# A change to a kernel

A Trainium2 kernel in Tile for eight cores. Each change is traced through the code before it is run; then its result is given, and at the end why.

## The inputs

From the reference program:

~~~python
D_MODEL = 1024
BATCH = 1
SEQ = 1024
DEPTH = 1
CONV_CH = D_MODEL // 2
CONV_K = 3
N_HEADS = 8
HEAD_DIM = (D_MODEL // 2) // N_HEADS
N_KV_HEADS = 2
GQA = N_HEADS // N_KV_HEADS
N_BRANCH = 3
CMP_BLOCK = 32
CMP_STRIDE = 16
CMP_HIDDEN = 256
SEL_BLOCK = 64
SEL_TOP = 16
WINDOW = 512
Q_BLOCK = 128
D_FF = ((8 * D_MODEL // 3 + 255) // 256) * 256
NORM_EPS = 1e-6
kernel_name = "hymba_conv_nsa_alibi_block"
_drawn_inputs = setup_float32
def setup_float32(seed: int = 0) -> dict:
    key = jax.random.key(0)
    ks = jax.random.split(key, 20)
    nrm = jax.random.normal
    d_in = sum(_proj_sizes())
    f = jnp.float32
    return {
        "x": nrm(ks[0], (BATCH, SEQ, D_MODEL), f),
        "norm1_g": 1.0 + 0.1 * nrm(ks[1], (DEPTH, D_MODEL), f),
        "w_in": nrm(ks[2], (DEPTH, D_MODEL, d_in), f) * D_MODEL ** -0.5,
        "conv_w": nrm(ks[3], (DEPTH, CONV_K, CONV_CH), f) * CONV_K ** -0.5,
        "k_cmp_pos": 0.1 * nrm(ks[4], (DEPTH, CMP_BLOCK, HEAD_DIM), f),
        "k_cmp_w1": nrm(ks[5], (DEPTH, CMP_BLOCK * HEAD_DIM, CMP_HIDDEN), f) * (CMP_BLOCK * HEAD_DIM) ** -0.5,
        "k_cmp_w2": nrm(ks[6], (DEPTH, CMP_HIDDEN, HEAD_DIM), f) * CMP_HIDDEN ** -0.5,
        "v_cmp_pos": 0.1 * nrm(ks[7], (DEPTH, CMP_BLOCK, HEAD_DIM), f),
        "v_cmp_w1": nrm(ks[8], (DEPTH, CMP_BLOCK * HEAD_DIM, CMP_HIDDEN), f) * (CMP_BLOCK * HEAD_DIM) ** -0.5,
        "v_cmp_w2": nrm(ks[9], (DEPTH, CMP_HIDDEN, HEAD_DIM), f) * CMP_HIDDEN ** -0.5,
        "gn_conv_g": 1.0 + 0.1 * nrm(ks[10], (DEPTH, CONV_CH), f),
        "gn_nsa_g": 1.0 + 0.1 * nrm(ks[11], (DEPTH, N_HEADS * HEAD_DIM), f),
        "w_out": nrm(ks[12], (DEPTH, CONV_CH + N_HEADS * HEAD_DIM, D_MODEL), f) * (CONV_CH + N_HEADS * HEAD_DIM) ** -0.5,
        "norm2_g": 1.0 + 0.1 * nrm(ks[13], (DEPTH, D_MODEL), f),
        "w_gate": nrm(ks[14], (DEPTH, D_MODEL, D_FF), f) * D_MODEL ** -0.5,
        "w_up": nrm(ks[15], (DEPTH, D_MODEL, D_FF), f) * D_MODEL ** -0.5,
        "w_down": nrm(ks[16], (DEPTH, D_FF, D_MODEL), f) * D_FF ** -0.5,
        "norm_f_g": 1.0 + 0.1 * nrm(ks[17], (D_MODEL,), f),
    }
def setup_float32(seed=0):
    import zlib
    import numpy as np
    out = dict(_drawn_inputs(seed))
    spreads = {}
    factors = {'k_cmp_pos': 8.0}
    for name, (base, spread) in spreads.items():
        noise = np.random.default_rng([zlib.crc32(name.encode()), seed]).standard_normal(out[name].shape)
        drawn = base * np.exp(spread * noise) if base else spread * noise
        out[name] = __import__('jax').numpy.asarray(drawn.astype(out[name].dtype))
    for name, factor in factors.items():
        out[name] = (out[name] * factor).astype(out[name].dtype)
    return out
def setup_inputs():
    return {k: jnp.asarray(v).astype(jnp.bfloat16) for k, v in setup_float32(0).items()}
~~~

## The kernel

This version passes the check below. Parts that the changes do not touch are left out, as marked.

~~~python
import numpy as np
import ml_dtypes
import concourse.bass as bass
from concourse import mybir
from concourse.libnrt import PhysicalAddress
from concourse.masks import make_identity
from concourse.replica_groups import get_dma_mask_from_physical, logical_to_physical_core_id
AF = mybir.ActivationFunctionType
ALU = mybir.AluOpType
AX = mybir.AxisListType
BF = mybir.dt.bfloat16
F32 = mybir.dt.float32
GROUPS = [list(range(8))]
NEG = -1e30
GC = 0.7978845608028654
EPS = 1e-6
def input_shard_spec():
    return {
        "k_cmp_w1": (None, None, ("core_a", "core_b", "hbm")),
        "v_cmp_w1": (None, None, ("core_a", "core_b", "hbm")),
        "w_gate": (None, None, "hbm"),
        "w_up": (None, None, "hbm"),
        "w_down": (None, "hbm", None),
    }
def _to(arm, r):
    base = arm.logical - arm.logical % 8
    phys = logical_to_physical_core_id(base + r, arm.node_id_4)
    mask = get_dma_mask_from_physical(arm.pa.phys, phys)
    return dict(pid=PhysicalAddress.from_phys(phys).pnc, routing_id=arm.pa.rid, dma_engine_mask=mask)
def _landed(arm, senders):
    base = arm.logical - arm.logical % 8
    to = logical_to_physical_core_id(base + arm.logical % 8, arm.node_id_4)
    return sum(bin(get_dma_mask_from_physical(logical_to_physical_core_id(base + r, arm.node_id_4), to)).count("1")
               for r in senders)
def _tables():
    j = np.arange(1024)
    kc = np.stack([np.ones(1024), 32.0 * (j // 32), j % 32, np.ones(1024), np.ones(1024)])
# ... lines 38 to 49 left out
    masks = np.concatenate([mu, mu.T, mw, mw.T, mcq], axis=1)
    hm = np.ones((8, 2))
    hm[0] = 0.0
    c = lambda v: np.ascontiguousarray(v).astype(ml_dtypes.bfloat16)
    return c(kc), c(qc), c(kcc), c(masks), c(mc.T), np.ascontiguousarray(hm).astype(np.float32)
def kernel(tc, ins, outs):
# ... lines 56 to 58 left out
    t_kc = nc.inline_tensor(kc_np, name="t_kc")
    t_qc = nc.inline_tensor(qc_np, name="t_qc")
    t_kcc = nc.inline_tensor(kcc_np, name="t_kcc")
    t_masks = nc.inline_tensor(masks_np, name="t_masks")
    t_mct = nc.inline_tensor(mct_np, name="t_mct")
    t_hm = nc.inline_tensor(hm_np, name="t_hm")
    w_in = ins["w_in"][0].rearrange("(k p) c -> p k c", p=128)
    w_out = ins["w_out"][0].rearrange("(k p) c -> p k c", p=128)
    w_gate = ins["w_gate"][0].rearrange("(k p) c -> p k c", p=128)
    w_up = ins["w_up"][0].rearrange("(k p) c -> p k c", p=128)
    w_down = ins["w_down"][0].rearrange("(k p) c -> p k c", p=128)
    with tc.sbuf_pool(name="sb", bufs=1) as sb, tc.sbuf_pool(name="wk", bufs=2) as wk, \
            tc.psum_pool(name="pp", bufs=2) as pp:
        def ps_a(name, dt=F32, shape=None):
            return pp.tile(shape or [128, 512], dt, name=name, tag="pa", bufs=3)
        def ps_b(name, dt=F32, shape=None):
            return pp.tile(shape or [128, 512], dt, name=name, tag="pb", bufs=2)
        def ps_o(name, dt=F32, shape=None):
            return pp.tile(shape or [128, 512], dt, name=name, tag="po", bufs=1)
        def sml(name, dt=F32, shape=None):
            return pp.tile(shape or [128, 512], dt, name=name, tag="sml", bufs=1)
        def mid(name, dt=F32, shape=None):
            return pp.tile(shape or [128, 512], dt, name=name, tag="mid", bufs=1)
        def wslot(name, tag, shape=None):
            return sb.tile(shape or [128, 8, 512], BF, name=name, tag=tag)
        pid = nc.sync.partition_id()
        def hold(dma, on):
            tc.add_manual_dep(dma.ins, on.ins.name, mybir.DependencyInfo(mybir.DependencyClass.Sync, mybir.DependencyReason.DATA), reason="exchange first")
        x_sb = sb.tile([128, 1024], BF, name="x_sb", tag="t8")
        nc.sync.dma_start(out=x_sb[:], in_=ins["x"][0, bass.ds(pid * 128, 128), :])
        xh = sb.tile([2, 1024], BF, name="xh", tag="t2")
        hoff = nc.sync.snap((pid * 128 + 1022) % 1024)
        nc.sync.dma_start(out=xh[:], in_=ins["x"][0, bass.ds(hoff, 2), :])
        vecs = sb.tile([68, 128], BF, name="vecs")
        nc.scalar.dma_start(out=vecs[0:8, :], in_=ins["norm1_g"].rearrange("o (r f) -> (o r) f", f=128))
        nc.scalar.dma_start(out=vecs[8:16, :], in_=ins["norm2_g"].rearrange("o (r f) -> (o r) f", f=128))
        nc.scalar.dma_start(out=vecs[16:20, :], in_=ins["gn_conv_g"].rearrange("o (r f) -> (o r) f", f=128))
        nc.scalar.dma_start(out=vecs[20:24, :], in_=ins["gn_nsa_g"].rearrange("o (r f) -> (o r) f", f=128))
        nc.scalar.dma_start(out=vecs[24:36, :], in_=ins["conv_w"].rearrange("o k (r f) -> (o k r) f", f=128))
        nc.scalar.dma_start(out=vecs[36:52, :], in_=ins["k_cmp_pos"].rearrange("o (r a) d -> (o r) (a d)", a=2))
        nc.scalar.dma_start(out=vecs[52:68, :], in_=ins["v_cmp_pos"].rearrange("o (r a) d -> (o r) (a d)", a=2))
        hm = sb.tile([2, 1], F32, name="hm")
        nc.sync.dma_start(out=hm[:], in_=t_hm[bass.ds(pid, 1), :].rearrange("o t -> t o"))
        w1 = {}
        wkv = sb.tile([128, 8, 792], BF, name="wkv", tag="B")
        wq = wslot("wq", "A")
        for half in range(2):
            nc.sync.dma_start(out=wkv[:, half * 4:half * 4 + 4], in_=w_in[:, half * 4:half * 4 + 4, 2048:2840])
        for half in range(2):
            nc.sync.dma_start(out=wq[:, half * 4:half * 4 + 4], in_=w_in[:, half * 4:half * 4 + 4, 1536:2048])
        for kind in ("k", "v"):
            w1[kind] = sb.tile([128, 16, 32], BF, name="w1" + kind)
            nc.sync.dma_start(out=w1[kind][:], in_=ins[kind + "_cmp_w1"][0].rearrange("(j p) c -> p j c", p=128))
        qas = {b: sb.tile([69, 1024], BF, name="qa" + b) for b in "swc"}
        kas = {b: sb.tile([69, 1024], BF, name="ka" + b) for b in "sw"}
        kac = sb.tile([69, 63], BF, name="kac")
        for b in "swc":
            nc.sync.dma_start(out=qas[b][65:69, :], in_=t_qc[bass.ds(pid, 1)].rearrange("o r t -> (o r) t"))
            nc.gpsimd.memset(qas[b][64:65, :], 0.0)
        for b in "sw":
            nc.sync.dma_start(out=kas[b][64:69, :], in_=t_kc[:, :])
        nc.sync.dma_start(out=kac[64:69, :], in_=t_kcc[:, :])
        masks = sb.tile([128, 1016], BF, name="masks")
        nc.sync.dma_start(out=masks[:], in_=t_masks[:, :])
        mU, mUT, mW, mWT = (masks[:, i * 128:(i + 1) * 128] for i in range(4))
        mC = masks[:, 512:1016]
        mCT = sb.tile([63, 1024], BF, name="mCT")
        nc.sync.dma_start(out=mCT[:], in_=t_mct[:, :])
        w2 = {}
        for kind in ("k", "v"):
            w2[kind] = sb.tile([32, 8, 64], BF, name="w2" + kind)
            nc.sync.dma_start(out=w2[kind][:], in_=ins[kind + "_cmp_w2"][0].rearrange("(r p) c -> p r c", p=32))
        idt = sb.tile([128, 128], BF, name="idt")
        make_identity(nc, idt[:])
        pv = sml("pv", BF, [128, 68])
        nc.tensor.transpose(pv[:], vecs[:], idt[0:68, 0:68])
        vT = sb.tile([128, 68], F32, name="vT")
        nc.vector.tensor_copy(vT[:], pv[:])
        posT = sb.tile([128, 32], BF, name="posT")
        nc.vector.tensor_copy(posT[:], pv[:, 36:68])
        g1T, g2T, gcT, gnT, cwT = vT[:, 0:8], vT[:, 8:16], vT[:, 16:20], vT[:, 20:24], vT[:, 24:36]
        eps_m = sb.tile([128, 1], F32, name="eps_m")
        nc.vector.memset(eps_m[:], -0.5)
        def rstd(ss, n, width, name):
            ms = sb.tile([n, 1], F32, name=name + "_ms")
            nc.gpsimd.tensor_scalar(ms[:], ss, 1.0 / width, EPS, op0=ALU.mult, op1=ALU.add)
            r = sb.tile([n, 1], F32, name=name + "_r")
            nc.gpsimd.tensor_tensor(r[:], ms[:], eps_m[0:n], op=ALU.pow)
            return r
        junk = sb.tile([128, 1024], BF, name="junk")
        ss1 = sb.tile([128, 1], F32, name="ss1")
        nc.scalar.activation(junk[:], x_sb[:], AF.Square, accum_out=ss1[:])
        r1 = rstd(ss1[:], 128, 1024, "n1")
        ssh = sb.tile([2, 1], F32, name="ssh")
        nc.scalar.activation(junk[0:2], xh[:], AF.Square, accum_out=ssh[:])
        rh = rstd(ssh[:], 2, 1024, "nh")
        rhm = sb.tile([2, 1], F32, name="rhm")
        nc.gpsimd.tensor_tensor(rhm[:], rh[:], hm[:], op=ALU.mult)
        u = sb.tile([128, 1024], BF, name="u", tag="t3")
        nc.vector.tensor_scalar(u[:], x_sb[:], r1[:], None, op0=ALU.mult)
        uh = sb.tile([2, 1024], BF, name="uh", tag="t1")
        nc.vector.tensor_scalar(uh[:], xh[:], rhm[:], None, op0=ALU.mult)
        uT = sb.tile([128, 8, 130], BF, name="uT")
        ptr = ps_a("ptr", BF, [128, 8, 128])
        for k in range(8):
            nc.tensor.transpose(ptr[:, k], u[:, k * 128:(k + 1) * 128], idt[:])
        pth = sml("pth", BF, [128, 8, 2])
        for k in range(8):
            nc.tensor.transpose(pth[:, k], uh[:, k * 128:(k + 1) * 128], idt[0:2, 0:2])
        for hf in range(2):
            ks = slice(hf * 4, hf * 4 + 4)
            nc.vector.tensor_tensor(uT[:, ks, 2:130], ptr[:, ks], g1T[:, ks].unsqueeze(2).to_broadcast([128, 4, 128]), op=ALU.mult)
        nc.vector.tensor_tensor(uT[:, :, 0:2], pth[:], g1T.unsqueeze(2).to_broadcast([128, 8, 2]), op=ALU.mult)
        cb = sb.tile([32, 2], F32, name="cb")
        for ki, kind in enumerate(("k", "v")):
            pb = sml("pb", F32, [32, 1])
            for j in range(16):
                nc.tensor.matmul(pb[:], w1[kind][:, j], posT[:, ki * 16 + j:ki * 16 + j + 1], start=j == 0, stop=j == 15)
            nc.vector.tensor_copy(cb[:, ki:ki + 1], pb[:])
        xoff = [256, 512, 0, 128]
        cx = sb.tile([128, 4, 64], BF, name="cx")
        kx1 = sb.tile([64, 2, 2, 128], BF, name="kx1")
        qx = sb.tile([64, 8, 128], BF, name="qx", tag="t6")
        kx = sb.tile([64, 8, 2, 128], BF, name="kx", tag="t4")
        vx = sb.tile([128, 8, 134], BF, name="vx", tag="t7")
        nc.gpsimd.memset(vx[:], 1.0)
        rhs = lambda k: uT[:, k, 2:130]
        for a in range(4):
            pk = ps_a("pk", F32, [128, 128])
            for k in range(8):
                nc.tensor.matmul(pk[:], wkv[:, k, xoff[a]:xoff[a] + 128], rhs(k), start=k == 0, stop=k == 7)
            for h in range(2):
                hs = slice(h * 64, h * 64 + 64)
                if a < 2:
                    nc.scalar.copy(kx1[:, h, a], pk[hs])
                else:
                    ev = pk[hs].rearrange("p (t e) -> p e t", e=2)
                    nc.vector.tensor_copy(cx[0:64, (a - 2) * 2 + h], ev[:, 0])
                    nc.vector.tensor_copy(cx[64:128, (a - 2) * 2 + h], ev[:, 1])
        ck = sb.tile([128, 4, 8, 64], BF, name="ck", tag="t5")
        ckr = sb.tile([128, 8, 256], BF, name="ckr", tag="t9")
        with tc.collective(replica_groups=GROUPS, shared_outs=[ckr[:]], sems=1, stream="c") as cc:
            (s0,) = cc.sems
            cc.remote_dma_broadcast_einops(ckr[:], cx[:].rearrange("p a t -> p (a t)"), remote_sem=s0, repeat="R p f -> S p R f")
            cc.wait_inc(s0, 16, acquire=[ckr[:]])
        for a in range(4):
            nc.gpsimd.tensor_copy(ck[:, a], ckr[:, :, a * 64:a * 64 + 64])
        for h in range(2):
            nc.gpsimd.tensor_copy(kx[:, 4 * h:4 * h + 4], kx1[:, h].unsqueeze(1).to_broadcast([64, 4, 2, 128]))
        pvn = ps_b("pvn", F32, [128, 512])
        for k in range(8):
            nc.tensor.matmul(pvn[:, 0:128], rhs(k), wkv[:, k, 384:512], start=k == 0, stop=k == 7)
        for k in range(8):
            nc.tensor.matmul(pvn[:, 128:280], rhs(k), wkv[:, k, 640:792], start=k == 0, stop=k == 7)
        for h in range(2):
            for b in range(2):
                nc.vector.tensor_copy(vx[:, 4 * h:4 * h + 4, b * 65:b * 65 + 64],
                                      pvn[:, b * 128 + h * 64:b * 128 + h * 64 + 64].unsqueeze(1).to_broadcast([128, 4, 64]))
        sg = sb.tile([128, 24], F32, name="sg")
        nc.scalar.activation(sg[:], pvn[:, 256:280], AF.Tanh, scale=0.5)
        nc.vector.tensor_scalar(vx[:, :, 130:133], sg[:].rearrange("p (s b) -> p s b", b=3), 0.5, 0.5, op0=ALU.mult, op1=ALU.add)
        for hq in range(2):
            pq = ps_b("pq", F32, [64, 4, 128])
            for s in range(4):
                hd = hq * 4 + s
                for k in range(8):
                    nc.tensor.matmul(pq[:, s], wq[:, k, hd * 64:hd * 64 + 64], rhs(k), start=k == 0, stop=k == 7)
            nc.scalar.activation(qx[:, hq * 4:hq * 4 + 4], pq[:], AF.Copy, scale=0.125)
        vr = sb.tile([128, 8, 134], BF, name="vr")
        rt = lambda ap: ap.rearrange("p (r t) -> p r t", t=128)
        with tc.collective(replica_groups=GROUPS, shared_outs=[vr[:], qas["s"][:], kas["s"][:], kas["w"][:]], sems=4, stream="a") as cc:
            s0, s1, s2, s3 = cc.sems
            P2P = "R p S f -> S p R f"
            cc.remote_dma_broadcast_einops(rt(kas["s"][0:64, :]), kx[:, :, 0], remote_sem=s0, rearrange=P2P)
            cc.remote_dma_broadcast_einops(rt(kas["w"][0:64, :]), kx[:, :, 1], remote_sem=s1, rearrange=P2P)
            cc.remote_dma_broadcast_einops(vr[:], vx[:], remote_sem=s2, rearrange=P2P)
            cc.remote_dma_broadcast_einops(rt(qas["s"][0:64, :]), qx[:], remote_sem=s3, rearrange=P2P)
            cc.wait_inc(s0, 16, acquire=[kas["s"][:]])
            cc.wait_inc(s1, 16, acquire=[kas["w"][:]])
            cc.wait_inc(s2, 16, acquire=[vr[:]])
            cc.wait_inc(s3, 16, acquire=[qas["s"][:]])
        xq = nc.vector.tensor_copy(qas["w"][0:64, :], qas["s"][0:64, :])
        nc.gpsimd.tensor_copy(qas["c"][0:64, :], qas["s"][0:64, :])
        hsb = sb.tile([32, 2, 2, 63], BF, name="hsb")
        ckf = ck[:].rearrange("p a r t -> p a (r t)")
        for ki, kind in enumerate(("k", "v")):
            ph = sml("ph", F32, [32, 2, 63])
            for j in range(16):
                nc.tensor.matmul(ph[:], w1[kind][:, j], ckf[:, ki * 2:ki * 2 + 2, j:j + 497:8], start=j == 0, stop=j == 15)
            hv = wk.tile([32, 2, 63], F32, name="hv")
            nc.scalar.activation(hv[:], ph[:], AF.Identity, bias=cb[:, ki:ki + 1])
            h2 = wk.tile([32, 2, 63], F32, name="h2")
            nc.gpsimd.tensor_tensor(h2[:], hv[:], hv[:], op=ALU.mult)
            h3 = wk.tile([32, 2, 63], F32, name="h3")
            nc.gpsimd.tensor_scalar(h3[:], h2[:], 0.044715, 1.0, op0=ALU.mult, op1=ALU.add)
            h4 = wk.tile([32, 2, 63], F32, name="h4")
            nc.gpsimd.tensor_tensor(h4[:], h3[:], hv[:], op=ALU.mult)
            h5 = wk.tile([32, 2, 63], F32, name="h5")
            nc.scalar.activation(h5[:], h4[:], AF.Tanh, scale=GC)
            nc.vector.scalar_tensor_tensor(hsb[:, :, ki], h5[:], 1.0, hv[:], op0=ALU.add, op1=ALU.mult)
        hx = sb.tile([32, 8, 126], BF, name="hx")
        for h in range(2):
            nc.gpsimd.tensor_copy(hx[:, 4 * h:4 * h + 4], hsb[:, h].rearrange("p k n -> p (k n)").unsqueeze(1).to_broadcast([32, 4, 126]))
        hr = sb.tile([32, 8, 126], BF, name="hr")
# ... lines 263 to 266 left out
        vac = sb.tile([63, 65], BF, name="vac")
# ... lines 268 to 271 left out
        hrx = nc.vector.tensor_scalar(kac[0:64, :], pkc[:], 0.5, None, op0=ALU.mult)
# ... lines 273 to 276 left out
        o_x = sb.tile([128, 2, 8, 64], BF, name="o_x", tag="t6")
        o_acc = sb.tile([128, 8, 64], F32, name="o_acc", tag="t2")
        gcol = {"s": 131, "w": 132, "c": 130}
        vcol = {"s": 0, "w": 65}
        def add_group(i0, b, po, mode):
            isl = slice(i0, i0 + 4)
            rec = wk.tile([128, 4], F32, name="rec", bufs=4)
            if b == "c":
                den = wk.tile([128, 4], F32, name="den", bufs=2)
# ... lines 286 to 289 left out
            cf = wk.tile([128, 4], F32, name="cf", bufs=4)
# ... lines 291 to 294 left out
            else:
                tmp = wk.tile([128, 4, 64], F32, name="tmp", bufs=2)
# ... lines 297 to 299 left out
                else:
                    for e in range(2):
                        for t in range(2):
                            nc.vector.tensor_tensor(o_x[:, t, i0 + e:i0 + 4:2], tmp[:, t::2], o_acc[:, i0 + t:i0 + 4:2], op=ALU.add)
        def put_max(b, i, nm):
            pr = sml("pr", F32, [65, 128])
            nc.tensor.matmul(pr[64:65, :], nm, idt[:], start=True, stop=True)
            nc.scalar.copy(qas[b][64:65, i * 128:(i + 1) * 128], pr[64:65, :])
        def keys(b, i):
            return list(range(0 if b == "s" else max(0, i - 4), i + 1))
        maxes = {}
        probs = {}
        def stage_a(b, i):
# ... lines 313 to 316 left out
            nm = wk.tile([128, 1], BF, name="nm", bufs=6)
            part = wk.tile([128, 2], F32, name="part", bufs=4) if nch > 1 else None
# ... lines 319 to 337 left out
        def stage_b(b, i):
# ... lines 339 to 341 left out
            pe = wk.tile([128, 1024], BF, name="pe", tag="b2", bufs=6)
            probs[b, i] = pe
            for c in range(0, len(js), 4):
                jc = js[c:c + 4]
                pt = ps_b("pt")
                for jj, j in enumerate(jc):
                    em = mUT if j == i else (mWT if (b == "w" and j == i - 4) else None)
                    dst = pt[:, jj * 128:(jj + 1) * 128]
                    nc.tensor.matmul(dst, kas[b][:, j * 128:(j + 1) * 128], qt, start=True, stop=em is None)
                    if em is not None:
                        nc.tensor.matmul(dst, idt[:], em, start=False, stop=True)
                nc.scalar.activation(pe[:, c * 128:(c + len(jc)) * 128], pt[:, 0:len(jc) * 128], AF.Exp)
        def stage_c(b, i, po):
            js = keys(b, i)
            pe = probs[b, i]
            for jj, j in enumerate(js):
                nc.tensor.matmul(po[:, i % 4], pe[:, jj * 128:(jj + 1) * 128], vr[:, j, vcol[b]:vcol[b] + 65],
                                 start=jj == 0, stop=jj == len(js) - 1)
        wc = {}
        for ci, nm_ in enumerate(("cc", "ch", "cb")):
            wc[nm_] = wslot("w" + nm_, "CDE"[ci])
            c0 = {"cb": 0, "cc": 512, "ch": 1024}[nm_]
            d_ = nc.sync.dma_start(out=wc[nm_][:], in_=w_in[:, :, c0:c0 + 512])
            hold(d_, xq if ci < 2 else hrx)
        woc = wslot("woc", "F", [128, 4, 1024])
        nc.sync.dma_start(out=woc[:], in_=w_out[:, 0:4])
        won = wslot("won", "G", [128, 4, 1024])
        nc.sync.dma_start(out=won[:], in_=w_out[:, 4:8])
        x2 = sb.tile([128, 2, 1024], BF, name="x2")
        nc.sync.dma_start(out=x2[:], in_=ins["x"][0, bass.ds((pid // 2) * 256, 256), :].rearrange("(s p) d -> p s d", p=128))
        wgt = sb.tile([128, 8, 1408], BF, name="wgt")
        wut = sb.tile([128, 8, 1408], BF, name="wut")
        wds = [sb.tile([128, 4, 1024], BF, name="wd0", tag="A"), sb.tile([128, 4, 1024], BF, name="wd1", tag="B")]
        gf = sb.tile([128, 1024], BF, name="gf", tag="t3")
        ffn_loads = []
        for c0, cw in ((0, 512), (512, 512), (1024, 384)):
            for wt, wsrc in ((wgt, w_gate), (wut, w_up)):
                ffn_loads.append(nc.sync.dma_start(out=wt[:, :, c0:c0 + cw], in_=wsrc[:, :, c0:c0 + cw]))
        for f0 in (0, 4):
            ffn_loads.append(nc.sync.dma_start(out=wds[f0 // 4][:], in_=w_down[:, f0:f0 + 4]))
        ffn_loads.append(nc.sync.dma_start(out=gf[:], in_=ins["norm_f_g"][:].partition_broadcast(128)))
        yg = sb.tile([128, 4, 128], BF, name="yg")
        ysq = sb.tile([128, 4, 128], BF, name="ysq")
        def conv_tile(c):
            pc = mid("pc", F32, [128, 390])
            for bi, nm_ in enumerate(("cc", "ch", "cb")):
                for k in range(8):
                    nc.tensor.matmul(pc[:, bi * 130:bi * 130 + 130], wc[nm_][:, k, c * 128:(c + 1) * 128], uT[:, k, :], start=k == 0, stop=k == 7)
            ccs = wk.tile([128, 390], F32, name="ccs", tag="b2", bufs=6)
            nc.scalar.copy(ccs[:], pc[:, 0:390])
            uu = wk.tile([128, 130], F32, name="uu")
            nc.gpsimd.tensor_tensor(uu[:], ccs[:, 0:130], ccs[:, 130:260], op=ALU.mult)
            t0 = wk.tile([128, 3, 128], F32, name="t0", tag="b2", bufs=6)
            for q in range(3):
                nc.gpsimd.tensor_scalar(t0[:, q], uu[:, q:q + 128], cwT[:, 4 * q + c:4 * q + c + 1], None, op0=ALU.mult)
            t1 = wk.tile([128, 128], F32, name="t1")
            nc.gpsimd.tensor_tensor(t1[:], t0[:, 0], t0[:, 1], op=ALU.add)
            t2 = wk.tile([128, 128], F32, name="t2")
            nc.gpsimd.tensor_tensor(t2[:], t1[:], t0[:, 2], op=ALU.add)
            y = wk.tile([128, 128], F32, name="y")
            nc.gpsimd.tensor_tensor(y[:], t2[:], ccs[:, 262:390], op=ALU.mult)
            nc.gpsimd.tensor_tensor(ysq[:, c], y[:], y[:], op=ALU.mult)
            nc.gpsimd.tensor_scalar(yg[:, c], y[:], gcT[:, c:c + 1], None, op0=ALU.mult)
        ones = sb.tile([128, 1], BF, name="ones")
        nc.vector.memset(ones[:], 1.0)
        co = sb.tile([128, 1024], BF, name="co", tag="t1")
        def conv_out():
            pss = sml("pss", F32, [128, 1])
            for c in range(4):
                nc.tensor.matmul(pss[:], ysq[:, c], ones[:], start=c == 0, stop=c == 3)
            ssc = sb.tile([128, 1], F32, name="ssc")
            nc.scalar.copy(ssc[:], pss[:])
            rc = rstd(ssc[:], 128, 512, "nc")
            for d in range(2):
                pco = mid("pco")
                for c in range(4):
                    nc.tensor.matmul(pco[:], yg[:, c], woc[:, c, d * 512:(d + 1) * 512], start=c == 0, stop=c == 3)
                nc.scalar.activation(co[:, d * 512:(d + 1) * 512], pco[:], AF.Copy, scale=rc[:])
        def cmp_branch():
# ... lines 421 to 424 left out
            mxc = sb.tile([128, 8], F32, name="mxc")
            nc.vector.tensor_reduce(mxc[:], psc[:].rearrange("p (i n) -> p i n", n=63), axis=AX.X, op=ALU.max)
            nmc = sb.tile([128, 8], BF, name="nmc")
            nc.vector.tensor_scalar(nmc[:], mxc[:], -1e29, -1.0, op0=ALU.max, op1=ALU.mult)
            pec = sb.tile([63, 1024], BF, name="pec", tag="t8")
# ... lines 430 to 446 left out
        pos_ = {}
        def do_c(n):
            b, i = units[n]
            if n % 4 == 0:
                pos_[n // 4] = ps_o("po", F32, [128, 4, 65])
            stage_c(b, i, pos_[n // 4])
            if n % 4 == 3:
                add_group(i // 4 * 4, b, pos_[n // 4], "first" if n < 4 or 8 <= n < 12 else ("mid" if n < 8 else "last"))
        LA = 2
# ... lines 456 to 470 left out
        o_r = sb.tile([128, 2, 8, 64], BF, name="o_r", tag="t7")
        co2 = sb.tile([128, 2, 1024], BF, name="co2", tag="t4")
# ... lines 473 to 483 left out
        hb = sb.tile([128, 2, 1024], F32, name="hb", tag="E")
        nc.gpsimd.tensor_tensor(hb[:], co2[:], x2[:], op=ALU.add)
        ov = o_r[:].rearrange("p s r f -> p s (r f)")
        h = sb.tile([128, 2, 1024], F32, name="h", tag="F")
        u2T = sb.tile([128, 8, 256], BF, name="u2T", tag="t5")
        def out_proj(t):
            ssn = sb.tile([128, 1], F32, name=f"ssn{t}")
            nc.scalar.activation(junk[:, 0:512], ov[:, t], AF.Square, accum_out=ssn[:])
            rn = rstd(ssn[:], 128, 512, f"nn{t}")
            pot = ps_o("pot", BF, [128, 4, 128])
            for c in range(4):
                nc.tensor.transpose(pot[:, c], ov[:, t, c * 128:(c + 1) * 128], idt[:])
            oT = wk.tile([128, 4, 128], BF, name="oT")
            nc.vector.tensor_tensor(oT[:], pot[:], gnT.unsqueeze(2).to_broadcast([128, 4, 128]), op=ALU.mult)
            ss2 = sb.tile([128, 2], F32, name=f"ss2{t}")
            for d in range(2):
                ds_ = slice(d * 512, (d + 1) * 512)
                pno = ps_b("pno")
                for c in range(4):
                    nc.tensor.matmul(pno[:], oT[:, c], won[:, c, ds_], start=c == 0, stop=c == 3)
                nc.vector.scalar_tensor_tensor(h[:, t, ds_], pno[:], rn[:], hb[:, t, ds_], op0=ALU.mult, op1=ALU.add)
                nc.scalar.activation(junk[:, ds_], h[:, t, ds_], AF.Square, accum_out=ss2[:, d:d + 1])
            ss2s = sb.tile([128, 1], F32, name=f"ss2s{t}")
            nc.gpsimd.tensor_tensor(ss2s[:], ss2[:, 0:1], ss2[:, 1:2], op=ALU.add)
            r2 = rstd(ss2s[:], 128, 1024, f"n2{t}")
            u2 = wk.tile([128, 1024], BF, name="u2", tag="b2", bufs=6)
            nc.vector.tensor_scalar(u2[:], h[:, t], r2[:], None, op0=ALU.mult)
            pu2 = ps_o("pu2", BF, [128, 8, 128])
            for k in range(8):
                nc.tensor.transpose(pu2[:, k], u2[:, k * 128:(k + 1) * 128], idt[:])
            for hf in range(2):
                ks = slice(hf * 4, hf * 4 + 4)
                nc.vector.tensor_tensor(u2T[:, ks, t * 128:(t + 1) * 128], pu2[:, ks], g2T[:, ks].unsqueeze(2).to_broadcast([128, 4, 128]), op=ALU.mult)
        act = sb.tile([128, 11, 256], BF, name="act")
        def gate_up(t):
            tk = slice(t * 128, t * 128 + 128)
            for f0, nf in ((0, 4), (4, 4), (8, 3)):
                cw = nf * 128
                pg = ps_a("pg")
                pu = ps_b("pu")
                for dst, wt in ((pg, wgt), (pu, wut)):
                    for f in range(nf):
                        for k in range(8):
                            nc.tensor.matmul(dst[:, f * 128:(f + 1) * 128], wt[:, k, (f0 + f) * 128:(f0 + f + 1) * 128], u2T[:, k, tk], start=k == 0, stop=k == 7)
                th = wk.tile([128, 512], F32, name="th", tag="b2", bufs=6)
                nc.scalar.activation(th[:, 0:cw], pg[:, 0:cw], AF.Tanh, scale=0.5)
                sl_ = wk.tile([128, 512], F32, name="sl_", tag="b2", bufs=6)
                nc.vector.scalar_tensor_tensor(sl_[:, 0:cw], th[:, 0:cw], 1.0, pg[:, 0:cw], op0=ALU.add, op1=ALU.mult)
                nc.vector.tensor_tensor(act[:, f0:f0 + nf, tk], sl_[:, 0:cw].rearrange("p (a b) -> p a b", b=128),
                                        pu[:, 0:cw].rearrange("p (a b) -> p a b", b=128), op=ALU.mult)
        gots = sb.tile([128, 2, 1024], BF, name="gots", tag="t9")
        def down(t):
            mine = wk.tile([128, 1024], F32, name="mine", tag="f4", bufs=2)
            part = wk.tile([128, 1024], BF, name="part_dn", tag="b2", bufs=6)
            got = gots[:, t]
            tk = slice(t * 128, t * 128 + 128)
            pds = [sml("pd"), mid("pd2")]
            for d in range(2):
                ds_ = slice(d * 512, (d + 1) * 512)
                for f in range(11):
                    nc.tensor.matmul(pds[d][:], act[:, f, tk], wds[f // 4][:, f % 4, ds_], start=f == 0, stop=f == 10)
                nc.scalar.activation(part[:, ds_], pds[d][:], AF.Copy, scale=0.5)
                nc.vector.scalar_tensor_tensor(mine[:, ds_], pds[d][:], 0.5, h[:, t, ds_], op0=ALU.mult, op1=ALU.add)
            with tc.collective(replica_groups=GROUPS, shared_outs=[got], sems=1, stream=f"d{t}") as cc:
                (s0,) = cc.sems
                for arm in tc.SwitchCoreId([mybir.EngineType.Pool], n=256):
                    cc.remote_dma(got, part[:], remote_sem=s0, **_to(arm, arm.logical % 8 ^ 1))
                cc.wait_inc(s0, 16, acquire=[got])
            return mine, got
        def finish(t, mine, got):
            hf_ = wk.tile([128, 1024], F32, name="hf_", tag="f4", bufs=2)
            ss3 = sb.tile([128, 2], F32, name=f"ss3{t}")
# ... lines 556 to 559 left out
            ss3s = sb.tile([128, 1], F32, name=f"ss3s{t}")
            nc.gpsimd.tensor_tensor(ss3s[:], ss3[:, 0:1], ss3[:, 1:2], op=ALU.add)
            r3 = rstd(ss3s[:], 128, 1024, f"n3{t}")
            fin = wk.tile([128, 1024], BF, name="fin", tag="b2", bufs=6)
            nc.vector.scalar_tensor_tensor(fin[:], hf_[:], r3[:], gf[:], op0=ALU.mult, op1=ALU.mult)
            allo = allos[t]
            with tc.collective(replica_groups=GROUPS, shared_outs=[allo[:]], sems=1, stream=f"g{t}") as cc:
                (s0,) = cc.sems
                for arm in tc.SwitchCoreId([mybir.EngineType.Pool], n=256):
                    r = arm.logical % 8
                    if r % 2 == t:
                        cc.remote_dma(allo[:, r // 2], fin[:], remote_sem=s0, **_to(arm, 0))
                    else:
                        cc.wait_entry_barrier(synchronizes=[allo[:]])
                    if r == 0:
                        cc.wait_inc(s0, _landed(arm, range(t, 8, 2)), acquire=[allo[:]])
            nc.sync.dma_start(out=out[0].rearrange("(r s p) f -> s p r f", p=128, s=2)[t], in_=allo[:])
        allos = [sb.tile([128, 4, 1024], BF, name=f"allo{t}", tag="CD"[t]) for t in range(2)]
        for t in range(2):
            nc.gpsimd.memset(allos[t][:], 0.0)
        out_proj(0)
        out_proj(1)
        wds.append(sb.tile([128, 4, 1024], BF, name="wd2", tag="G"))
        nc.sync.dma_start(out=wds[2][:, 0:3], in_=w_down[:, 8:11])
        gate_up(0)
        mg = down(0)
        gate_up(1)
# ... lines 587 to 590 left out
~~~

## The check

Each version is built for the chip and then run in the instruction-level simulator with its race detector on. The run must end, and the outputs must be finite and agree with the reference within bounds. A version can fail by a data race, a semaphore race, a deadlock, NaN or inf, wrong values, a read of memory that it has not written, or a refusal by the build. The simulator fills memory that was never written with NaN and refuses most reads of bytes that still belong to an earlier tile. Tile gives a tile its slot at its first write; tiles of one tag take their slots in the order in which the code first writes them, while other ready work may be reordered; a deadlock over slots is found when the kernel is built. The race detector takes semaphore waits and drains, with what follows from them, as order. Queue order serves between TensorE's matmuls and transposes, except in the row-tile case below; on another engine it does not order a compute instruction's write after an earlier compute instruction's read, whatever the distance. It also counts as data races, when nothing orders them, two engines on one PSUM bank and 32-partition quadrant, reads included; two matmuls from different row tiles of one tiling mode into one bank and quadrant; and two Pool instructions in which different Q7 cores both read or both write the same 16 partitions, the cores being counted from each operand's start partition. A wait on an engine's compute instruction covers its earlier compute instructions. Most reads of SBUF or PSUM bytes last written under another tensor's name are refused, padding included.

## Change 1, to the kernel above

~~~diff
--- before.py
+++ after.py
@@ -82,13 +82,35 @@
         def wslot(name, tag, shape=None):
             return sb.tile(shape or [128, 8, 512], BF, name=name, tag=tag)
         pid = nc.sync.partition_id()
-        def hold(dma, on):
-            tc.add_manual_dep(dma.ins, on.ins.name, mybir.DependencyInfo(mybir.DependencyClass.Sync, mybir.DependencyReason.DATA), reason="exchange first")
+        DC, DR = mybir.DependencyClass, mybir.DependencyReason
+        def hold(ins_, on, cls=DC.Sync):
+            tc.add_manual_dep(ins_.ins, on.ins.name, mybir.DependencyInfo(cls, DR.DATA), reason="load order")
+        last_load = []
+        def ld(dst, src, on=None):
+            d = nc.sync.dma_start(out=dst, in_=src)
+            if last_load:
+                hold(d, last_load[-1], DC.NoSync)
+            if on is not None:
+                hold(d, on)
+            last_load.append(d)
+            return d
+        warm = sb.tile([128, 512], BF, name="warm")
+        nc.vector.memset(warm[:], 0.0)
+        wact = sb.tile([128, 1], F32, name="wact")
+        nc.scalar.activation(wact[:], warm[:, 0:1], AF.Exp)
         x_sb = sb.tile([128, 1024], BF, name="x_sb", tag="t8")
-        nc.sync.dma_start(out=x_sb[:], in_=ins["x"][0, bass.ds(pid * 128, 128), :])
+        ld(x_sb[:], ins["x"][0, bass.ds(pid * 128, 128), :])
+        wkv = sb.tile([128, 8, 792], BF, name="wkv", tag="B")
+        wq = wslot("wq", "A")
+        for half in range(2):
+            ld(wkv[:, half * 4:half * 4 + 4], w_in[:, half * 4:half * 4 + 4, 2048:2840])
         xh = sb.tile([2, 1024], BF, name="xh", tag="t2")
         hoff = nc.sync.snap((pid * 128 + 1022) % 1024)
-        nc.sync.dma_start(out=xh[:], in_=ins["x"][0, bass.ds(hoff, 2), :])
+        ld(xh[:], ins["x"][0, bass.ds(hoff, 2), :])
+        hm = sb.tile([2, 1], F32, name="hm")
+        ld(hm[:], t_hm[bass.ds(pid, 1), :].rearrange("o t -> t o"))
+        for half in range(2):
+            ld(wq[:, half * 4:half * 4 + 4], w_in[:, half * 4:half * 4 + 4, 1536:2048])
         vecs = sb.tile([68, 128], BF, name="vecs")
         nc.scalar.dma_start(out=vecs[0:8, :], in_=ins["norm1_g"].rearrange("o (r f) -> (o r) f", f=128))
         nc.scalar.dma_start(out=vecs[8:16, :], in_=ins["norm2_g"].rearrange("o (r f) -> (o r) f", f=128))
@@ -97,39 +119,22 @@
         nc.scalar.dma_start(out=vecs[24:36, :], in_=ins["conv_w"].rearrange("o k (r f) -> (o k r) f", f=128))
         nc.scalar.dma_start(out=vecs[36:52, :], in_=ins["k_cmp_pos"].rearrange("o (r a) d -> (o r) (a d)", a=2))
         nc.scalar.dma_start(out=vecs[52:68, :], in_=ins["v_cmp_pos"].rearrange("o (r a) d -> (o r) (a d)", a=2))
-        hm = sb.tile([2, 1], F32, name="hm")
-        nc.sync.dma_start(out=hm[:], in_=t_hm[bass.ds(pid, 1), :].rearrange("o t -> t o"))
-        w1 = {}
-        wkv = sb.tile([128, 8, 792], BF, name="wkv", tag="B")
-        wq = wslot("wq", "A")
-        for half in range(2):
-            nc.sync.dma_start(out=wkv[:, half * 4:half * 4 + 4], in_=w_in[:, half * 4:half * 4 + 4, 2048:2840])
-        for half in range(2):
-            nc.sync.dma_start(out=wq[:, half * 4:half * 4 + 4], in_=w_in[:, half * 4:half * 4 + 4, 1536:2048])
-        for kind in ("k", "v"):
-            w1[kind] = sb.tile([128, 16, 32], BF, name="w1" + kind)
-            nc.sync.dma_start(out=w1[kind][:], in_=ins[kind + "_cmp_w1"][0].rearrange("(j p) c -> p j c", p=128))
+        w1 = {kind: sb.tile([128, 16, 32], BF, name="w1" + kind) for kind in ("k", "v")}
         qas = {b: sb.tile([69, 1024], BF, name="qa" + b) for b in "swc"}
         kas = {b: sb.tile([69, 1024], BF, name="ka" + b) for b in "sw"}
         kac = sb.tile([69, 63], BF, name="kac")
-        for b in "swc":
-            nc.sync.dma_start(out=qas[b][65:69, :], in_=t_qc[bass.ds(pid, 1)].rearrange("o r t -> (o r) t"))
-            nc.gpsimd.memset(qas[b][64:65, :], 0.0)
-        for b in "sw":
-            nc.sync.dma_start(out=kas[b][64:69, :], in_=t_kc[:, :])
-        nc.sync.dma_start(out=kac[64:69, :], in_=t_kcc[:, :])
         masks = sb.tile([128, 1016], BF, name="masks")
-        nc.sync.dma_start(out=masks[:], in_=t_masks[:, :])
         mU, mUT, mW, mWT = (masks[:, i * 128:(i + 1) * 128] for i in range(4))
         mC = masks[:, 512:1016]
         mCT = sb.tile([63, 1024], BF, name="mCT")
-        nc.sync.dma_start(out=mCT[:], in_=t_mct[:, :])
-        w2 = {}
-        for kind in ("k", "v"):
-            w2[kind] = sb.tile([32, 8, 64], BF, name="w2" + kind)
-            nc.sync.dma_start(out=w2[kind][:], in_=ins[kind + "_cmp_w2"][0].rearrange("(r p) c -> p r c", p=32))
+        w2 = {kind: sb.tile([32, 8, 64], BF, name="w2" + kind) for kind in ("k", "v")}
         idt = sb.tile([128, 128], BF, name="idt")
         make_identity(nc, idt[:])
+        for b in "swc":
+            nc.gpsimd.memset(qas[b][64:65, :], 0.0)
+        wps = mid("wps")
+        for _ in range(26):
+            nc.tensor.matmul(wps[:, 0:256], warm[:, 0:128], warm[:, 0:256], start=True, stop=True)
         pv = sml("pv", BF, [128, 68])
         nc.tensor.transpose(pv[:], vecs[:], idt[0:68, 0:68])
         vT = sb.tile([128, 68], F32, name="vT")
@@ -149,52 +154,52 @@
         ss1 = sb.tile([128, 1], F32, name="ss1")
         nc.scalar.activation(junk[:], x_sb[:], AF.Square, accum_out=ss1[:])
         r1 = rstd(ss1[:], 128, 1024, "n1")
-        ssh = sb.tile([2, 1], F32, name="ssh")
-        nc.scalar.activation(junk[0:2], xh[:], AF.Square, accum_out=ssh[:])
-        rh = rstd(ssh[:], 2, 1024, "nh")
-        rhm = sb.tile([2, 1], F32, name="rhm")
-        nc.gpsimd.tensor_tensor(rhm[:], rh[:], hm[:], op=ALU.mult)
         u = sb.tile([128, 1024], BF, name="u", tag="t3")
         nc.vector.tensor_scalar(u[:], x_sb[:], r1[:], None, op0=ALU.mult)
-        uh = sb.tile([2, 1024], BF, name="uh", tag="t1")
-        nc.vector.tensor_scalar(uh[:], xh[:], rhm[:], None, op0=ALU.mult)
         uT = sb.tile([128, 8, 130], BF, name="uT")
         ptr = ps_a("ptr", BF, [128, 8, 128])
         for k in range(8):
             nc.tensor.transpose(ptr[:, k], u[:, k * 128:(k + 1) * 128], idt[:])
-        pth = sml("pth", BF, [128, 8, 2])
-        for k in range(8):
-            nc.tensor.transpose(pth[:, k], uh[:, k * 128:(k + 1) * 128], idt[0:2, 0:2])
-        for hf in range(2):
-            ks = slice(hf * 4, hf * 4 + 4)
-            nc.vector.tensor_tensor(uT[:, ks, 2:130], ptr[:, ks], g1T[:, ks].unsqueeze(2).to_broadcast([128, 4, 128]), op=ALU.mult)
-        nc.vector.tensor_tensor(uT[:, :, 0:2], pth[:], g1T.unsqueeze(2).to_broadcast([128, 8, 2]), op=ALU.mult)
-        cb = sb.tile([32, 2], F32, name="cb")
-        for ki, kind in enumerate(("k", "v")):
-            pb = sml("pb", F32, [32, 1])
-            for j in range(16):
-                nc.tensor.matmul(pb[:], w1[kind][:, j], posT[:, ki * 16 + j:ki * 16 + j + 1], start=j == 0, stop=j == 15)
-            nc.vector.tensor_copy(cb[:, ki:ki + 1], pb[:])
+        nc.vector.tensor_tensor(uT[:, 0:4, 2:130], ptr[:, 0:4], g1T[:, 0:4].unsqueeze(2).to_broadcast([128, 4, 128]), op=ALU.mult)
+        for k in range(4, 8):
+            nc.scalar.activation(uT[:, k, 2:130], ptr[:, k], AF.Copy, scale=g1T[:, k:k + 1])
+        def halo():
+            ssh = sb.tile([2, 1], F32, name="ssh")
+            nc.scalar.activation(junk[0:2], xh[:], AF.Square, accum_out=ssh[:])
+            rh = rstd(ssh[:], 2, 1024, "nh")
+            rhm = sb.tile([2, 1], F32, name="rhm")
+            nc.gpsimd.tensor_tensor(rhm[:], rh[:], hm[:], op=ALU.mult)
+            uh = sb.tile([2, 1024], BF, name="uh", tag="t1")
+            nc.vector.tensor_scalar(uh[:], xh[:], rhm[:], None, op0=ALU.mult)
+            pth = sml("pth", BF, [128, 8, 2])
+            for k in range(8):
+                nc.tensor.transpose(pth[:, k], uh[:, k * 128:(k + 1) * 128], idt[0:2, 0:2])
+            nc.vector.tensor_tensor(uT[:, :, 0:2], pth[:], g1T.unsqueeze(2).to_broadcast([128, 8, 2]), op=ALU.mult)
         xoff = [256, 512, 0, 128]
         cx = sb.tile([128, 4, 64], BF, name="cx")
-        kx1 = sb.tile([64, 2, 2, 128], BF, name="kx1")
         qx = sb.tile([64, 8, 128], BF, name="qx", tag="t6")
         kx = sb.tile([64, 8, 2, 128], BF, name="kx", tag="t4")
         vx = sb.tile([128, 8, 134], BF, name="vx", tag="t7")
         nc.gpsimd.memset(vx[:], 1.0)
         rhs = lambda k: uT[:, k, 2:130]
-        for a in range(4):
+        for a in (2, 3, 0, 1):
             pk = ps_a("pk", F32, [128, 128])
             for k in range(8):
                 nc.tensor.matmul(pk[:], wkv[:, k, xoff[a]:xoff[a] + 128], rhs(k), start=k == 0, stop=k == 7)
             for h in range(2):
                 hs = slice(h * 64, h * 64 + 64)
                 if a < 2:
-                    nc.scalar.copy(kx1[:, h, a], pk[hs])
+                    src = pk[hs].unsqueeze(1).to_broadcast([64, 4, 128])
+                    if h:
+                        nc.vector.tensor_copy(kx[:, 4:8, a], src)
+                    else:
+                        nc.scalar.copy(kx[:, 0:4, a], src)
                 else:
                     ev = pk[hs].rearrange("p (t e) -> p e t", e=2)
                     nc.vector.tensor_copy(cx[0:64, (a - 2) * 2 + h], ev[:, 0])
-                    nc.vector.tensor_copy(cx[64:128, (a - 2) * 2 + h], ev[:, 1])
+                    cxe = nc.scalar.copy(cx[64:128, (a - 2) * 2 + h], ev[:, 1])
+        for kind in ("k", "v"):
+            ld(w1[kind][:], ins[kind + "_cmp_w1"][0].rearrange("(j p) c -> p j c", p=128), on=cxe)
         ck = sb.tile([128, 4, 8, 64], BF, name="ck", tag="t5")
         ckr = sb.tile([128, 8, 256], BF, name="ckr", tag="t9")
         with tc.collective(replica_groups=GROUPS, shared_outs=[ckr[:]], sems=1, stream="c") as cc:
@@ -203,8 +208,6 @@
             cc.wait_inc(s0, 16, acquire=[ckr[:]])
         for a in range(4):
             nc.gpsimd.tensor_copy(ck[:, a], ckr[:, :, a * 64:a * 64 + 64])
-        for h in range(2):
-            nc.gpsimd.tensor_copy(kx[:, 4 * h:4 * h + 4], kx1[:, h].unsqueeze(1).to_broadcast([64, 4, 2, 128]))
         pvn = ps_b("pvn", F32, [128, 512])
         for k in range(8):
             nc.tensor.matmul(pvn[:, 0:128], rhs(k), wkv[:, k, 384:512], start=k == 0, stop=k == 7)
@@ -217,13 +220,21 @@
         sg = sb.tile([128, 24], F32, name="sg")
         nc.scalar.activation(sg[:], pvn[:, 256:280], AF.Tanh, scale=0.5)
         nc.vector.tensor_scalar(vx[:, :, 130:133], sg[:].rearrange("p (s b) -> p s b", b=3), 0.5, 0.5, op0=ALU.mult, op1=ALU.add)
-        for hq in range(2):
-            pq = ps_b("pq", F32, [64, 4, 128])
-            for s in range(4):
-                hd = hq * 4 + s
-                for k in range(8):
-                    nc.tensor.matmul(pq[:, s], wq[:, k, hd * 64:hd * 64 + 64], rhs(k), start=k == 0, stop=k == 7)
-            nc.scalar.activation(qx[:, hq * 4:hq * 4 + 4], pq[:], AF.Copy, scale=0.125)
+        pq = ps_b("pq", F32, [128, 4, 128])
+        for s in range(4):
+            for k in range(8):
+                nc.tensor.matmul(pq[:, s], wq[:, k, s * 128:s * 128 + 128], rhs(k), start=k == 0, stop=k == 7)
+        nc.vector.tensor_scalar(qx[:, 1::2], pq[64:128], 0.125, None, op0=ALU.mult)
+        qxe = nc.scalar.activation(qx[:, 0::2], pq[0:64], AF.Copy, scale=0.125)
+        for b in "swc":
+            ld(qas[b][65:69, :], t_qc[bass.ds(pid, 1)].rearrange("o r t -> (o r) t"), on=qxe)
+        for b in "sw":
+            ld(kas[b][64:69, :], t_kc[:, :])
+        ld(kac[64:69, :], t_kcc[:, :])
+        ld(masks[:], t_masks[:, :])
+        ld(mCT[:], t_mct[:, :])
+        for kind in ("k", "v"):
+            ld(w2[kind][:], ins[kind + "_cmp_w2"][0].rearrange("(r p) c -> p r c", p=32))
         vr = sb.tile([128, 8, 134], BF, name="vr")
         rt = lambda ap: ap.rearrange("p (r t) -> p r t", t=128)
         with tc.collective(replica_groups=GROUPS, shared_outs=[vr[:], qas["s"][:], kas["s"][:], kas["w"][:]], sems=4, stream="a") as cc:
@@ -239,6 +250,13 @@
             cc.wait_inc(s3, 16, acquire=[qas["s"][:]])
         xq = nc.vector.tensor_copy(qas["w"][0:64, :], qas["s"][0:64, :])
         nc.gpsimd.tensor_copy(qas["c"][0:64, :], qas["s"][0:64, :])
+        halo()
+        cb = sb.tile([32, 2], F32, name="cb")
+        for ki, kind in enumerate(("k", "v")):
+            pb = sml("pb", F32, [32, 1])
+            for j in range(16):
+                nc.tensor.matmul(pb[:], w1[kind][:, j], posT[:, ki * 16 + j:ki * 16 + j + 1], start=j == 0, stop=j == 15)
+            nc.vector.tensor_copy(cb[:, ki:ki + 1], pb[:])
         hsb = sb.tile([32, 2, 2, 63], BF, name="hsb")
         ckf = ck[:].rearrange("p a r t -> p a (r t)")
         for ki, kind in enumerate(("k", "v")):
@@ -361,25 +379,20 @@
         for ci, nm_ in enumerate(("cc", "ch", "cb")):
             wc[nm_] = wslot("w" + nm_, "CDE"[ci])
             c0 = {"cb": 0, "cc": 512, "ch": 1024}[nm_]
-            d_ = nc.sync.dma_start(out=wc[nm_][:], in_=w_in[:, :, c0:c0 + 512])
-            hold(d_, xq if ci < 2 else hrx)
+            ld(wc[nm_][:], w_in[:, :, c0:c0 + 512], on={0: xq, 2: hrx}.get(ci))
         woc = wslot("woc", "F", [128, 4, 1024])
-        nc.sync.dma_start(out=woc[:], in_=w_out[:, 0:4])
+        ld(woc[:], w_out[:, 0:4])
         won = wslot("won", "G", [128, 4, 1024])
-        nc.sync.dma_start(out=won[:], in_=w_out[:, 4:8])
+        ld(won[:], w_out[:, 4:8])
         x2 = sb.tile([128, 2, 1024], BF, name="x2")
-        nc.sync.dma_start(out=x2[:], in_=ins["x"][0, bass.ds((pid // 2) * 256, 256), :].rearrange("(s p) d -> p s d", p=128))
+        ld(x2[:], ins["x"][0, bass.ds((pid // 2) * 256, 256), :].rearrange("(s p) d -> p s d", p=128))
         wgt = sb.tile([128, 8, 1408], BF, name="wgt")
         wut = sb.tile([128, 8, 1408], BF, name="wut")
         wds = [sb.tile([128, 4, 1024], BF, name="wd0", tag="A"), sb.tile([128, 4, 1024], BF, name="wd1", tag="B")]
         gf = sb.tile([128, 1024], BF, name="gf", tag="t3")
-        ffn_loads = []
-        for c0, cw in ((0, 512), (512, 512), (1024, 384)):
+        for c0, cw in ((0, 512), (512, 512)):
             for wt, wsrc in ((wgt, w_gate), (wut, w_up)):
-                ffn_loads.append(nc.sync.dma_start(out=wt[:, :, c0:c0 + cw], in_=wsrc[:, :, c0:c0 + cw]))
-        for f0 in (0, 4):
-            ffn_loads.append(nc.sync.dma_start(out=wds[f0 // 4][:], in_=w_down[:, f0:f0 + 4]))
-        ffn_loads.append(nc.sync.dma_start(out=gf[:], in_=ins["norm_f_g"][:].partition_broadcast(128)))
+                ld(wt[:, :, c0:c0 + cw], wsrc[:, :, c0:c0 + cw])
         yg = sb.tile([128, 4, 128], BF, name="yg")
         ysq = sb.tile([128, 4, 128], BF, name="ysq")
         def conv_tile(c):
@@ -488,7 +501,7 @@
         u2T = sb.tile([128, 8, 256], BF, name="u2T", tag="t5")
         def out_proj(t):
             ssn = sb.tile([128, 1], F32, name=f"ssn{t}")
-            nc.scalar.activation(junk[:, 0:512], ov[:, t], AF.Square, accum_out=ssn[:])
+            sq = nc.scalar.activation(junk[:, 0:512], ov[:, t], AF.Square, accum_out=ssn[:])
             rn = rstd(ssn[:], 128, 512, f"nn{t}")
             pot = ps_o("pot", BF, [128, 4, 128])
             for c in range(4):
@@ -514,6 +527,7 @@
             for hf in range(2):
                 ks = slice(hf * 4, hf * 4 + 4)
                 nc.vector.tensor_tensor(u2T[:, ks, t * 128:(t + 1) * 128], pu2[:, ks], g2T[:, ks].unsqueeze(2).to_broadcast([128, 4, 128]), op=ALU.mult)
+            return sq
         act = sb.tile([128, 11, 256], BF, name="act")
         def gate_up(t):
             tk = slice(t * 128, t * 128 + 128)
@@ -575,12 +589,16 @@
                         cc.wait_inc(s0, _landed(arm, range(t, 8, 2)), acquire=[allo[:]])
             nc.sync.dma_start(out=out[0].rearrange("(r s p) f -> s p r f", p=128, s=2)[t], in_=allo[:])
         allos = [sb.tile([128, 4, 1024], BF, name=f"allo{t}", tag="CD"[t]) for t in range(2)]
+        out_proj(0)
+        got_o = out_proj(1)
         for t in range(2):
-            nc.gpsimd.memset(allos[t][:], 0.0)
-        out_proj(0)
-        out_proj(1)
+            nc.vector.memset(allos[t][:], 0.0)
+        for wt, wsrc in ((wgt, w_gate), (wut, w_up)):
+            ld(wt[:, :, 1024:1408], wsrc[:, :, 1024:1408], on=got_o)
         wds.append(sb.tile([128, 4, 1024], BF, name="wd2", tag="G"))
-        nc.sync.dma_start(out=wds[2][:, 0:3], in_=w_down[:, 8:11])
+        for q in range(3):
+            ld(wds[q][:, 0:min(4, 11 - 4 * q)], w_down[:, 4 * q:min(11, 4 * q + 4)])
+        ld(gf[:], ins["norm_f_g"][:].partition_broadcast(128))
         gate_up(0)
         mg = down(0)
         gate_up(1)
~~~

### Trace

1. Hunks in the diff's order.
 - `hold` takes a dependency class. `ld` issues SP loads chained by NoSync edges.
 - New `warm` (1 KiB per partition) and `wact`. The x, wkv, xh, hm and wq loads are reordered.
 - The w1, qas, kas, kac, masks, mCT and w2 tiles are still made here, but their loads move later. The `qas[b][64:65]` memsets move behind `make_identity`. 26 matmuls go into `wps` (tag `mid`).
 - The halo work becomes `halo()`, called after exchange "a". The upper half of uT is evacuated by ScalarE.
 - `kx1` is removed, and kx is written straight from `pk`. The loop order is (2, 3, 0, 1). w1 loads are held on `cxe`.
 - q becomes one `pq` of [128, 4, 128]. The qas, kas and table loads follow `qxe`.
 - `cb` moves behind `halo()`.
 - Conv and FFN weights use `ld`, and `ffn_loads` disappears. The last gate/up columns, w_down and gf load at the end, held on `got_o`. The `allos` memsets move to VectorE, after `out_proj`.

2. Load chain: can a held load stand ahead of a load that its own hold needs? The SP order is x, wkv×2, xh, hm, wq×2, w1×2 (after `cxe`), qas×3 (after `qxe`), kas×2, kac, masks, mCT, w2×2, wcc (after `xq`), wch, wcb (after `hrx`), woc, won, x2, four wgt/wut pieces, two tail pieces (after `got_o`), wds×3, gf.
 - `cxe` is the copy for a=3, h=1; a=0 and a=1 do not reassign it. It needs x, wkv and vecs. vecs comes on the ACT queue.
 - `qxe` needs wq, which is ahead.
 - `xq` needs exchange "a", whose shared tiles are written by the qas and kas loads, all ahead.
 - `hrx` writes `kac[0:64]` and follows the hidden layer: w1, `cb`, w2 and ck, all ahead. Lines 263 to 266 are left out.
 - `got_o` is the Square in `out_proj(1)`, which reads `ov`, a view of o_r. The printed inputs on that path include masks, vr, qas, kas, won and x2, all ahead.
 Every edge points backwards, so the printed lines give no cycle.

3. Slots: does a moved first write overtake an earlier tile of its tag?
 - t2: xh, then `o_acc`. xh is now read in `halo()`, still in code before `add_group` runs.
 - t1: uh is first written in `halo()`, and co in `conv_out` later.
 - t3: u, then gf, now at the end.
 - A and B: wq and wkv, then wd0 and wd1 at the end.
 - C and D: wcc and wch, then the allos, whose memset now comes after `out_proj`. These wait for conv matmuls, which need nothing from allos.
 - G: won, then wd2. Both `out_proj` calls, which read won, precede it.
 Order is unchanged in each tag, and no release waits on a later tile.

4. PSUM. `mid("wps")` is [128, 512] F32, one bank, and `mid` has one slot. The banks remain 3+2+1+1+1 = 8. Each matmul writes 256 columns with start=True from `warm`, which VectorE memset in full first. Nothing reads wps. The next `mid` tile is `pc` and waits for its release.
 In `sml` the order pv, pth, pb, pb, ph is as before. `pth` waits for uh, and `pb` for w1 and posT; neither needs a later `sml` tile.

5. Shared banks: `ptr` is [128, 8, 128] BF, 2048 bytes, one bank. VectorE reads columns 0:4 and ScalarE reads 4:8. Is that a collision? The Trainium skill's PSUM page makes two different engines on one bank and quadrant an error, reads included. Tile's bank tracking serializes any same-bank pair of engines within a tensor, and both accesses go through `ptr`. The same holds for `ev[:, 0]` (VectorE) and `ev[:, 1]` (ScalarE) in `pk`. The two halves of `pq`, and the h=0 and h=1 copies of `pk`, also lie in different quadrants.

6. Operands.
 - `uT[:, k, 2:130]` is [128, 128], as is `ptr[:, k]`. The scale `g1T[:, k:k+1]` is an F32 [128, 1] view of vT, written by `tensor_copy` from `pv`. The product equals the old multiply.
 - `kx[:, 0:4, a]` is [64, 4, 128], and `src` is [64, 128] broadcast to it. h=0 reads partitions 0:64 into slots 0..3; h=1 reads 64:128 into slots 4..7. That is the head mapping the old `4*h` copy made from `kx1[:, h]`. a=0 and a=1 fill both indices of kx's third dimension.
 - cx gets indices 0, 1 for a=2 and 2, 3 for a=3, evens on the low half and odds on the high half, as before.
 No VectorE operation here has two SBUF tensor inputs, so the quadrant hang does not arise.

7. q projection. For s=0, columns 0:128 put head 0 on partitions 0:64 and head 1 on 64:128. For s=2, columns 256:384 give heads 4 and 5. For s=3, columns 384:512 give 6 and 7. `qx[:, 1::2]` selects 1, 3, 5, 7 and takes `pq[64:128]`, shape [64, 4, 128]; `qx[:, 0::2]` takes the lower half. Both scale by 0.125. `pq` is 2 KiB, one bank, and each s is its own accumulation of eight matmuls on separate columns, finished before the next starts. Head order is preserved.

8. Reads before writes. Does anything read `uT[:, :, 0:2]` before `halo()`? `rhs(k)` is 2:130 only. The first printed reader of all 130 columns is `conv_tile`, which only lines after `halo()` can call. The halo write to columns 0:2 shares no element with the earlier reads.
 - qas rows 64 (Pool memset) and 65:69 (load), and kas rows 64:69, precede exchange "a", whose acquire covers the whole tiles. Rows 0:64 come from it.
 - kac rows 64:69 load before `hrx` fills 0:64.
 - wgt and wut: columns 0:1024 load early and 1024:1408 before `gate_up(0)`.
 - wds slices: q=0 is 0:4 of w_down, q=1 is 4:8, q=2 is 8:11 into `wds[2][:, 0:3]`. `down` reads f=0..10, so the unfilled fourth block is never read.
 - allos are fully memset before the gather, including on cores whose allo receives nothing.

9. Pool neighbours: the row-64 memsets start at partition 64, so their core count starts there. They now stand behind `make_identity` and before n1's `rstd`, which run from partition 0. Could that be the cross-core case? The GPSIMD page of the Trainium skill warns about partitions written by a different core in a preceding Pool instruction and then read. The memsets write qas only, and idt, n1_ms and vx are other tensors. The first Pool reader of those qas tiles is the copy `qas["c"][0:64, :]`, which takes rows 0:64 of qas["s"] after the exchange. No byte is shared, although the detector's wording about partitions leaves some doubt here.

10. Names and space. `kx1` has no printed reader left. `ffn_loads` has none either, but lines 456 to 470, 473 to 483 and 587 to 590 are left out and are not guessed at. `hold` can still be called with two arguments. Space grows by `warm` (1024 B) and a small `wact`, and falls by kx1 (2·2·128·2 = 1024 B). The growth is small, so no sum is formed.

11. Weighing. Exchanges keep their semaphores and counts, and the removed Pool broadcast took no explicit wait with it. The riskiest new access is the split read of `ptr` by two engines in one bank, closed by Tile's same-bank serialization. Behind it come the SP chain, closed by the backward edges of step 2, and the row-64 memsets' new neighbours. The forecast is a pass, with residual risk in the left-out lines and the Pool rule.

Verdict before the run: it passes the check (chance of passing: 82 in 100).

### Result

The version passed the check.

## Why change 1 passed

A near version read memory that it had not written, or went out of bounds:

~~~text
concourse.bass_interp.WorkerFailure: Worker process crashed during simulation: 8 (exit code 1)
Worker 8 raised RuntimeError: Attempt to read data for sbuf tensor allo0_1730 (id: 176) accessed memory that's potentially conflicting with
- wcc_503 (line 83, id: 66)
~~~

From that version to this one:

~~~diff
--- before.py
+++ after.py
@@ -592,4 +592,6 @@
         out_proj(0)
         got_o = out_proj(1)
+        for t in range(2):
+            nc.vector.memset(allos[t][:], 0.0)
         for wt, wsrc in ((wgt, w_gate), (wut, w_up)):
             ld(wt[:, :, 1024:1408], wsrc[:, :, 1024:1408], on=got_o)
~~~

The place where this change could most easily break is the moved zeroing of `allos`. In `finish`, every core runs `nc.sync.dma_start(out=out[0]...[t], in_=allo[:])`, but only core 0 receives data: all sends go to `_to(arm, 0)`, and for each t four senders fill `allo[:, r // 2]`, 0 to 3. On the other seven cores nothing else printed writes `allo`.

`allos[0]` has tag `C`, the slot of `wcc`, and `allos[1]` has tag `D`, the slot of `wch`. So on those seven cores the output DMA would read another tile's bytes. The deciding rule is in the check: most reads of SBUF or PSUM bytes last written under another tensor's name are refused, and the message shows that this one was.

`nc.vector.memset(allos[t][:], 0.0)`, after `out_proj(1)`, writes the whole tile on every core under the name allo. The earlier kernel had the same protection from `nc.gpsimd.memset(allos[t][:], 0.0)`.

The near version lacks exactly the two lines of that loop. Its message names `allo0_1730` against `wcc_503`, the tag `C` pair. It does not say which place in the group worker 8 has, so the count of seven cores comes from the code alone. A fault on `allo1` against `wch` is likely too, but not run. The pass is a simulator result only.

On a chip. No chip run of this version is shown, and a pass in the simulator leaves that open.

The trace in hindsight. The forecast was right. Step 8 decided it: "allos are fully memset before the gather, including on cores whose allo receives nothing". Step 3 had already named the shared slots, `wcc` and `wch`.

Step 8 is false in one clause: "whose acquire covers the whole tiles", said of qas and kas. The acquires name `qas["s"]`, `kas["s"]` and `kas["w"]` only; `qas["w"]` and `qas["c"]` are in no collective and take rows 0:64 from `xq` and the Pool copy.

The result settles, in the simulator, step 9's doubt over the row-64 memsets and step 5's split reads. Steps 2 and 10 rested partly on left-out lines.

To carry over. When a change moves or replaces the zeroing of a tile that reuses another tile's tag, check on each core separately that the whole tile is still written under its own name before a read that every core executes, such as the output DMA of a gather that only one core receives.
